# A change to a kernel

A Trainium2 kernel in Tile. Each change is traced through the code before it is run; then its result is given, and at the end why.

## The inputs

From the reference program:

~~~python
D_MODEL = 1024
BATCH = 1
SEQ = 512
DEPTH = 2
GRID_W = 64
CTX_LEN = 256
N_BRANCH = 3
N_MOD = 6
ATTN_HEADS = D_MODEL // 256
ATTN_HD = 64
ATTN_VD = 2 * ATTN_HD
ATTN_W = ATTN_HEADS * ATTN_VD
QBLOCK = 128
ROPE_BASE = 10000.0
ROPE_AXIS_DIM = ATTN_HD // 2
ROPE_FREQS = ROPE_AXIS_DIM // 2
LAMBDA_INIT_BASE = 0.8
LAMBDA_INIT_AMP = 0.6
LAMBDA_INIT_RATE = 0.3
POOL_WINDOWS = (2, 4, 8, 16)
POOL_GROUPS = len(POOL_WINDOWS)
POOL_W = D_MODEL // 2
POOL_GC = POOL_W // POOL_GROUPS
HYENA_W = D_MODEL // 2
HYENA_ORDER = 2
HYENA_SHORT = 3
HYENA_BANDS = 16
HYENA_EMB = 2 * HYENA_BANDS + 1
HYENA_FFN = 64
HYENA_FAST_DECAY = 0.3
HYENA_SLOW_DECAY = 1.5
HYENA_TARGET = 1e-2
FFN_HIDDEN = -(-(8 * D_MODEL) // (3 * 256)) * 256
Q0 = 0
K0 = Q0 + ATTN_W
V0 = K0 + ATTN_W
P0 = V0 + ATTN_W
H0 = P0 + POOL_W
G0 = H0 + (HYENA_ORDER + 1) * HYENA_W
IN_W = G0 + N_BRANCH * D_MODEL
EPS = 1e-6
kernel_name = 'hybrid_diffattn_pool_hyena_dit'
~~~

The reference program's inputs, by name, type and shape:

~~~text
x: float32 [1, 512, 1024]
c: float32 [1, 1024]
ctx: float32 [1, 256, 1024]
c_ctx: float32 [1024]
w_mod: float32 [2, 1024, 6144]
b_mod: float32 [2, 6144]
norm1_g: float32 [2, 1024]
norm2_g: float32 [2, 1024]
w_in: float32 [2, 1024, 6656]
lam_qk: float32 [2, 4, 64]
subln_g: float32 [2, 128]
w_attn_o: float32 [2, 512, 1024]
w_pool: float32 [2, 4, 128, 128]
pool_scale: float32 [2, 512]
w_pool_o: float32 [2, 512, 1024]
w_short: float32 [2, 3, 1536]
b_short: float32 [2, 1536]
hf_w1: float32 [2, 33, 64]
hf_b1: float32 [2, 64]
hf_freq1: float32 [2, 64]
hf_w2: float32 [2, 64, 64]
hf_b2: float32 [2, 64]
hf_freq2: float32 [2, 64]
hf_w3: float32 [2, 64, 2048]
hy_bias: float32 [2, 2, 512]
w_hy_o: float32 [2, 512, 1024]
w_out: float32 [2, 1024, 1024]
w_ffn_in: float32 [2, 1024, 5632]
w_ffn_out: float32 [2, 2816, 1024]
final_g: float32 [1024]
~~~

## The kernel

This version passes the check below. Parts that the changes do not touch are left out, as marked.

~~~python
import math
from contextlib import ExitStack
import numpy as np
import concourse.bass as bass
import concourse.tile as tile
from concourse import mybir
from concourse._compat import with_exitstack
F32 = mybir.dt.float32
F32R = mybir.dt.float32r
AF = mybir.ActivationFunctionType
ALU = mybir.AluOpType
AX = mybir.AxisListType
P = 128
D = 1024
L = 512
C = 256
T = L + C
KD = 8
FH = 22
HEADS = 4
EPS = 1e-6
WIN = (2, 4, 8, 16)
PADC = 8
MAGIC = 12582912.0
INV2PI = 0.15915494309189535
PI_LO = 3.1415925
C1 = 6.28125
C2 = 0.0019340515136718750
C3 = 1.2556660135463881e-06
R_N1, R_N2, R_BM, R_SUB, R_PS, R_WS, R_BS, R_HF = 0, 8, 16, 64, 65, 69, 105, 117
NCOL = 121
FFN_PARTS = (8, 7, 7)
GF = ((1, 1, 1, 4), (2, 2, 2, 4))
def constants():
    f = np.float32
    c = {}
    c["ident"] = np.eye(P, dtype=f)
    w = 2.0 * np.pi * (np.arange(P) + 0.5) / 256.0
    s = np.arange(P)
    ang = s[:, None] * w[None, :]
    c["dft"] = np.stack([np.cos(ang), -np.sin(ang)], 1).astype(f)
    ang = w[:, None] * (s[None, :] + 128)
    c["idft"] = np.stack([np.cos(ang) / 128.0, -np.sin(ang) / 128.0], 1).astype(f)
    sg = np.where(s % 2 == 0, 1.0, -1.0)
# ... lines 45 to 57 left out
    mx = math.log(1e-2) / 0.3
# ... lines 59 to 92 left out
def layouts(inp):
# ... lines 94 to 97 left out
    cols = np.empty((2, P, NCOL), np.float32)
# ... lines 99 to 106 left out
    d["cols"] = cols
    def tiles(w, n):
        k, m = w.shape[1] // P, w.shape[2] // n
        return np.ascontiguousarray(w.reshape(-1, k, P, m, n).transpose(0, 3, 2, 1, 4)).reshape(-1, m, P, k * n)
    d["w_mod_first"] = tiles(inp["w_mod"][0:1, :, 0:2 * D], P)
    d["w_in"] = tiles(inp["w_in"], P)
    d["w_out"] = tiles(inp["w_out"], P)
    d["w_ffn_in"] = tiles(inp["w_ffn_in"], P)
    d["w_ffn_out"] = tiles(inp["w_ffn_out"], P)
    for n in ("w_attn_o", "w_pool_o", "w_hy_o"):
        d[n] = tiles(inp[n], 2 * P)
    for n in ("w_mod", "lam_qk", "w_pool", "hf_w1", "hf_w2", "hf_w3", "hy_bias", "final_g"):
        d[n] = np.ascontiguousarray(inp[n])
    return d
@with_exitstack
def build(ctx: ExitStack, tc: tile.TileContext, io: dict, out: bass.AP, dbg=None):
    nc = tc.nc
    V, A, PE, SP = nc.vector, nc.scalar, nc.tensor, nc.sync
    cst = ctx.enter_context(tc.tile_pool(name="cst", bufs=1))
    sm = ctx.enter_context(tc.tile_pool(name="sm", bufs=4))
    wp = ctx.enter_context(tc.tile_pool(name="wp", bufs=2))
    keep = ctx.enter_context(tc.tile_pool(name="keep", bufs=1))
    dr = ctx.enter_context(tc.tile_pool(name="dr", bufs=1, space=bass.MemoryType.DRAM))
    uid = [0]
    def nm(s):
        uid[0] += 1
        return f"{s}{uid[0]}"
    ph = {}
    def phase(name, **tags):
        st = ExitStack()
        ph["pool"] = st.enter_context(tc.tile_pool(name=name, bufs=1, reuse_waits="tile"))
        ph["tags"] = tags
        return st
    def PT(tag, n, shape, dt=F32):
        size, cnt = ph["tags"][tag]
        assert int(np.prod(shape[1:])) * 4 <= size, (tag, n, shape)
        return ph["pool"].tile(shape, dt, tag=tag, name=nm(n), bufs=cnt)
    def TA(n, dt=F32R, shape=None):
        return keep.tile(shape or [P, T], dt, tag="a", name=nm(n), bufs=16)
    def TH(n, dt=F32):
        return keep.tile([P, T], dt, tag="h", name=nm(n), bufs=8)
    def TP(n, dt=F32, shape=None):
        return PT("p", n, shape or [P, min(ph["tags"]["p"][0] // 4, T)], dt)
    def TB(n, dt=F32, shape=None):
        return PT("b", n, shape or [P, 512], dt)
    def SM(n, w, bufs=4):
        return sm.tile([P, w], F32, tag=f"sm{w}x{bufs}", name=nm(n), bufs=bufs)
    def CT(n, shape, dt=F32):
        return cst.tile(shape, dt, tag=n, name=n)
    ps = {}
    def open_psum(layer):
        st = ExitStack()
        ps["pool"] = st.enter_context(tc.tile_pool(name=f"ps{layer}", bufs=4, space=bass.MemoryType.PSUM))
        ps["layer"] = layer
        return st
    def PX(n="x"):
        return ps["pool"].tile([P, 512], F32, tag="x", name=nm(n), bufs=4)
    LAT, CTX = (0, L), (L, C)
    HALF = ((0, 256), (256, 256))
    class Acc:
        def __init__(self, rng):
            self.rng = rng
            if ps["layer"] == 0:
                t = ps["pool"].tile([P, 1024], F32, tag="d", name=nm("d"), bufs=2)
# ... lines 171 to 173 left out
            else:
                t = ps["pool"].tile([P, 512], F32, tag="d", name=nm("d"), bufs=4)
                self.aps = [t[:, c:c + n] if c < L else PX("dx")[:, 0:n] for c, n in rng]
                self.whole = [(a, c, n) for a, (c, n) in zip(self.aps, rng)]
        def segs(self):
            return [(a, c, n) for a, (c, n) in zip(self.aps, self.rng)]
        def pieces(self):
            return self.whole
    def split_to(hi, lo, src):
        A.copy(hi, src)
        V.tensor_tensor(out=lo, in0=src, in1=hi.bitcast(F32), op=ALU.subtract)
    def units(src, K, mts, xs, rng, evict):
        per = 2 if K <= 4 else 1
        def step(m):
            n = K * per * P
            raw = wp.tile([P, 1024], F32, tag="wr", name=nm("wr"), bufs=3)
            SP.dma_start(out=raw[:, 0:n], in_=src(m))
            wh = wp.tile([P, 1024], F32R, tag="wh", name=nm("wh"), bufs=2)
            wl = wp.tile([P, 1024], F32R, tag="wl", name=nm("wl"), bufs=2)
            with tc.high_priority(offset=3000):
                split_to(wh[:, 0:n], wl[:, 0:n], raw[:, 0:n])
            x = xs() if callable(xs) else xs
            for j in range(per):
                acc = Acc(rng)
                for k in range(K):
                    for pi, (w, xi) in enumerate(((wh, 0), (wh, 1), (wl, 0))):
                        c0 = (k * per + j) * P
                        for o, c, nn in acc.segs():
                            PE.matmul(o, w[:, c0:c0 + P], x[k][xi][:, c:c + nn],
                                      start=(k == 0 and pi == 0), stop=(k == K - 1 and pi == 2))
                evict(m + j, acc)
        return [lambda m=m: step(m) for m in mts]
    def rstd(src, n, inv_n, name):
        t = SM(name + "t", n)
        V.tensor_scalar(out=t[:], in0=src, scalar1=inv_n, scalar2=EPS, op0=ALU.mult, op1=ALU.add)
# ... lines 209 to 213 left out
        V.tensor_tensor(out=q[:], in0=r[:], in1=r[:], op=ALU.mult)
        V.tensor_tensor(out=q[:], in0=q[:], in1=t[:], op=ALU.mult)
        V.tensor_scalar(out=q[:], in0=q[:], scalar1=-0.5, scalar2=1.5, op0=ALU.mult, op1=ALU.add)
        r2 = SM(name + "z", n)
        V.tensor_tensor(out=r2[:], in0=r[:], in1=q[:], op=ALU.mult)
# ... lines 219 to 227 left out
    def sumsq_add(st, hk, c0, n):
        cs = slice(c0, c0 + n)
        if c0 not in st:
            st[c0] = keep.tile([P, L], F32, tag="ssq", name=nm("ssq"), bufs=2)
            A.activation(st[c0][:, 0:n], hk[:, cs], AF.Square)
        else:
            sq = TB("sq")
            A.activation(sq[:, 0:n], hk[:, cs], AF.Square)
            V.tensor_tensor(out=st[c0][:, 0:n], in0=st[c0][:, 0:n], in1=sq[:, 0:n], op=ALU.add)
    def stats(src, n):
        o = PX("st")
        for j in range(n):
            PE.matmul(o[:, j:j + 1], src[:, j * P:(j + 1) * P], ones[:, 0:1], start=True, stop=True)
        return o[:, 0:n]
    def norm_range(hs, st, rng, g, sh, a):
        c0, n = rng
        s = 0 if c0 < L else 1
        r = rstd(stats(st[c0], n // P), n // P, 1.0 / D, "n")
        b = spread(r, 0, n // P)
        cs = slice(c0, c0 + n)
        for k in range(KD):
            if len(a) <= k:
                a.append((TA("ah"), TA("al")))
            hi, lo = a[k]
            t = TB("nt")
            V.scalar_tensor_tensor(out=t[:, 0:n], in0=hs[k][:, cs], scalar=g[s][:, k:k + 1], in1=b,
                                   op0=ALU.mult, op1=ALU.mult)
            A.activation(hi[:, cs], t[:, 0:n], AF.Identity, bias=sh[s][:, k:k + 1])
            V.scalar_tensor_tensor(out=lo[:, cs], in0=t[:, 0:n], scalar=sh[s][:, k:k + 1],
                                   in1=hi[:, cs].bitcast(F32), op0=ALU.add, op1=ALU.subtract)
    cols = [CT(f"cols{l}", [P, NCOL]) for l in range(2)]
    mods = [CT(f"mod{l}", [P, 48, 2]) for l in range(2)]
    cact = CT("cact", [P, 8, 2])
    def mod_first(n, tag):
        o = PX("mo")
        ov = o[:, 0:16].rearrange("p (m v) -> p m v", v=2)
        for m in range(8):
            src = io["w_mod_first"][0, n * 8 + m]
            if tag == "a":
                hv = [TA("wm", F32, [P, 512]) for _ in range(2)]
                for h in range(2):
                    SP.dma_start(out=hv[h][:], in_=src[:, h * 512:(h + 1) * 512])
                raw = [hv[k // 4][:, (k % 4) * P:(k % 4 + 1) * P] for k in range(8)]
            else:
                t = PT(tag, "wm", [P, 1024])
                SP.dma_start(out=t[:], in_=src)
                raw = [t[:, k * P:(k + 1) * P] for k in range(8)]
            for k in range(8):
                PE.matmul(ov[:, m, :], raw[k], cact[:, k, :], start=(k == 0), stop=(k == 7))
        for v in range(2):
            V.tensor_tensor(out=mods[0][:, n * 8:n * 8 + 8, v], in0=ov[:, :, v],
                            in1=cols[0][:, R_BM + n * 8:R_BM + n * 8 + 8], op=ALU.add)
    def mod_steps(l, n, nv):
        for hf in range(2):
            acc = [TB("ma") for _ in range(nv)]
            for k in range(8):
                raw = TB("mr")
                SP.dma_start(out=raw[:], in_=io["w_mod"][l][k * P:(k + 1) * P,
                                                           n * 1024 + hf * 512:n * 1024 + (hf + 1) * 512])
                for v in range(nv):
                    sc = cact[:, k, v:v + 1]
                    if k == 0:
                        V.tensor_scalar(out=acc[v][:], in0=raw[:], scalar1=sc, scalar2=None, op0=ALU.mult)
                    else:
                        V.scalar_tensor_tensor(out=acc[v][:], in0=raw[:], scalar=sc, in1=acc[v][:],
                                               op0=ALU.mult, op1=ALU.add)
                if k < 7:
                    yield False
            o = PX("mo")
            for v in range(nv):
                for m in range(4):
                    PE.matmul(o[:, v * 4 + m:v * 4 + m + 1], acc[v][:, m * P:(m + 1) * P], ones[:, 0:1],
                              start=True, stop=True)
            m0 = n * 8 + hf * 4
            for v in range(nv):
                V.tensor_tensor(out=mods[l][:, m0:m0 + 4, v], in0=o[:, v * 4:v * 4 + 4],
                                in1=cols[l][:, R_BM + m0:R_BM + m0 + 4], op=ALU.add)
            yield True
    background = []
    whole = [True]
    def pump(n=1):
        while n and background:
            try:
                whole[0] = next(background[0])
                n -= 1
            except StopIteration:
                background.pop(0)
    def settle():
        while not whole[0]:
            pump()
    def finish():
        while background:
            pump()
    def norm_cols(l, which, nv):
        sc = 1 if which == 0 else 4
        r = R_N1 if which == 0 else R_N2
        g, sh = [], []
        for v in range(nv):
            t = CT(f"g{l}{which}{v}", [P, 8])
            V.scalar_tensor_tensor(out=t[:], in0=mods[l][:, sc * 8:sc * 8 + 8, v], scalar=1.0,
                                   in1=cols[l][:, r:r + 8], op0=ALU.add, op1=ALU.mult)
            s = CT(f"s{l}{which}{v}", [P, 8])
            V.tensor_copy(s[:], mods[l][:, (sc - 1) * 8:sc * 8, v])
            g.append(t)
            sh.append(s)
        return g, sh
    HY0 = dict(fm=(3072, 4), mh=(3072, 2), b=(2048, 10), y=(4096, 4), w=(4096, 1), u=(6144, 2),
               kl=(14336, 1), kc=(6144, 1))
    HY1 = dict(fm=(2048, 4), mh=(2048, 2), b=(2048, 9), y=(4096, 4), w=(4096, 1), u=(6144, 2), kl=(14336, 2))
    psum = open_psum(0)
    pst = phase("hyena0", **HY0)
    SP.dma_start(out=cact[:], in_=io["cc"])
    SP.dma_start(out=cols[0][:], in_=io["cols"][0])
    ident = CT("ident", [P, P])
    SP.dma_start(out=ident[:], in_=io["ident"])
    ones = CT("ones", [P, P])
    V.memset(ones[:], 1.0)
    hs = [TH("h") for _ in range(KD)]
    for k in range(KD):
        SP.dma_start(out=hs[k][:], in_=io["ht"][k])
    A.activation(cact[:], cact[:], AF.Silu)
    mod_first(1, "a")
    dft = TB("dftraw")
    SP.dma_start(out=dft[:, 0:256], in_=io["dft"].rearrange("p r f -> p (r f)"))
    idft = CT("idft", [P, 2, P])
    SP.dma_start(out=idft[:], in_=io["idft"])
    sgn = CT("sgn", [P, 2])
    SP.dma_start(out=sgn[:], in_=io["sgn"])
    st = {}
    for k in range(KD):
        for c0, n in (LAT, CTX):
            sumsq_add(st, hs[k], c0, n)
    dfth, dftl, idfth, idftl = (CT(n, [P, 2, P], F32R) for n in ("dfth", "dftl", "idfth", "idftl"))
    split_to(dfth[:].rearrange("p r f -> p (r f)"), dftl[:].rearrange("p r f -> p (r f)"), dft[:, 0:256])
    split_to(idfth[:], idftl[:], idft[:])
    def sin_of(dst, src, b, f, n):
        w = src.shape[1]
        x, t = TB("sx")[:, 0:w], TB("sn")[:, 0:w]
        V.tensor_scalar(out=x, in0=src, scalar1=b, scalar2=f, op0=ALU.add, op1=ALU.mult)
        V.tensor_scalar(out=t, in0=x, scalar1=INV2PI, scalar2=MAGIC, op0=ALU.mult, op1=ALU.add)
        V.tensor_scalar(out=t, in0=t, scalar1=-MAGIC, scalar2=None, op0=ALU.add)
        for cc in (C1, C2, C3):
            V.scalar_tensor_tensor(out=x, in0=t, scalar=-cc, in1=x, op0=ALU.mult, op1=ALU.add)
        V.tensor_scalar(out=x, in0=x, scalar1=PI_LO, scalar2=-PI_LO, op0=ALU.min, op1=ALU.max)
        A.activation(dst, x, AF.Sin)
    def filter_mlp(l):
        W = T if l == 0 else L
        rng = [LAT, CTX] if l == 0 else [LAT]
        z = [PT("fm", "z", [P, W]) for _ in range(2)]
        for d in range(2):
            SP.dma_start(out=z[d][0:33, 0:W], in_=io["zt"][:, d, 0:W])
        w12 = TB("w12", shape=[P, 2, 64])
        SP.dma_start(out=w12[0:33, 0, :], in_=io["hf_w1"][l])
        SP.dma_start(out=w12[0:64, 1, :], in_=io["hf_w2"][l])
        SP.dma_start(out=w12[64:128, 1, :], in_=io["hf_w2"][l])
        cl = cols[l]
        acc = Acc(rng)
        for d in range(2):
            for o, c0, nn in acc.segs():
                PE.matmul(o[64 * d:64 * d + 64, :], w12[0:33, 0, :], z[d][0:33, c0:c0 + nn], start=True, stop=True)
        h1 = PT("fm", "fh1", [P, W])
        for i, (o, c0, nn) in enumerate(acc.segs()):
            sin_of(h1[:, c0:c0 + nn], o, cl[:, R_HF:R_HF + 1], cl[:, R_HF + 1:R_HF + 2], i)
        acc = Acc(rng)
        for d in range(2):
            rs = slice(64 * d, 64 * d + 64)
            for o, c0, nn in acc.segs():
                PE.matmul(o[rs, :], w12[rs, 1, :], h1[rs, c0:c0 + nn], start=True, stop=True)
        h2 = PT("fm", "fh2", [P, W])
        for i, (o, c0, nn) in enumerate(acc.segs()):
            sin_of(h2[:, c0:c0 + nn], o, cl[:, R_HF + 2:R_HF + 3], cl[:, R_HF + 3:R_HF + 4], i)
        hh, hl = PT("mh", "fhh", [P, W], F32R), PT("mh", "fhl", [P, W], F32R)
        split_to(hh[:, 0:W], hl[:, 0:W], h2[:, 0:W])
        raw = PT("y", "w3", [P, 2, 512])
        for d in range(2):
            SP.dma_start(out=raw[64 * d:64 * d + 64].rearrange("p o c -> p (o c)"),
                         in_=io["hf_w3"][l][:, d * 1024:(d + 1) * 1024])
        w3 = PT("w", "w3", [P, 2, 512])
        V.tensor_copy(w3[:], raw[:])
        return hh, hl, w3
    def w3_cols(mlp, cg):
        w = TB("w3s", F32R, [P, 2, 2, P])
        src = mlp[2][:, :, cg * P:(cg + 1) * P]
        A.copy(w[:, 0], src)
        V.tensor_tensor(out=w[:, 1], in0=src, in1=w[:, 0].bitcast(F32), op=ALU.subtract)
        return w
    def filters(l, mlp, cg, lat):
        hh, hl, _ = mlp
# ... lines 416 to 421 left out
        K = PT("kl" if lat else "kc", "K", [P, 2, nd, 2, P])
        acc = TB("fa", shape=[P, 2, 2, P])
        af = acc[:].rearrange("p b o c -> p (b o c)")
        pairs = [-4, -2, 2, 0] if lat else [-2, 0]
        G = {}
# ... lines 427 to 435 left out
        SP.dma_start(out=brow[:, 0, :].rearrange("q (o c) -> q o c", o=2), in_=io["hy_bias"][l:l + 1, :, cc])
# ... lines 437 to 519 left out
    class Conv:
        def __init__(self, l, mlp, cg, lat):
            self.l, self.mlp, self.cg, self.lat = l, mlp, cg, lat
            self.nb = 4 if lat else 2
            self.w = self.nb * P
            self.base = 0 if lat else L
            self.ready = False
        def filt(self):
            if not self.ready:
                self.K, self.rinv = filters(self.l, self.mlp, self.cg, self.lat)
                self.ready = True
        def start(self, v, x1, x2):
            nb, w = self.nb, self.w
            self.x2 = x2
            dg = TB("dgr", shape=[P, P])
            V.tensor_scalar(out=dg[:], in0=ident[:], scalar1=self.rinv[:, 0:1], scalar2=None, op0=ALU.mult)
            o, o2 = PX("vt"), PX("x1t")
            for b in range(nb):
                ts = slice(self.base + b * P, self.base + (b + 1) * P)
                PE.transpose(o[:, b * P:(b + 1) * P], v[:, ts], ident[:])
                PE.matmul(o2[:, b * P:(b + 1) * P], x1[:, ts], dg[:], start=True, stop=True)
            vh, vl = TB("vh", F32R), TB("vl", F32R)
            split_to(vh[:, 0:w], vl[:, 0:w], o[:, 0:w])
            self.xt = TB("x1s")
            A.copy(self.xt[:, 0:w], o2[:, 0:w])
            self.U = forward(vh, vl, nb)
        def first(self):
            self.y = spectral(self.K, 0, self.U, self.nb)
        def middle(self):
            nb, w, y = self.nb, self.w, self.y
            yh, yl = PT("y", "yh", [P, nb, 2, P], F32R), PT("y", "yl", [P, nb, 2, P], F32R)
            split_to(yh[:], yl[:], y[:])
            o = PX("zo")
            n = 0
            for r in range(2):
                for a, bb in ((idfth, yh), (idfth, yl), (idftl, yh)):
                    PE.matmul(o[:, 0:w], a[:, r, :], bb[:, :, r, :], start=(n == 0), stop=(n == 5))
                    n += 1
            z = TB("z")
            V.tensor_tensor(out=z[:, 0:w], in0=o[:, 0:w], in1=self.xt[:, 0:w], op=ALU.mult)
            zh, zl = TB("zh", F32R), TB("zl", F32R)
            split_to(zh[:, 0:w], zl[:, 0:w], z[:, 0:w])
            self.U = forward(zh, zl, nb)
        def second(self):
            nb, w = self.nb, self.w
            ds = slice(self.base, self.base + w)
            y = spectral(self.K, 1, self.U, nb)
            o = PX("yo")
            for i in range(nb):
                for r in range(2):
                    PE.matmul(o[:, i * P:(i + 1) * P], y[:, i, r, :], idft[:, r, :], start=(r == 0), stop=(r == 1))
            V.scalar_tensor_tensor(out=self.x2[:, ds], in0=o[:, 0:w], scalar=self.rinv[:, 1:2],
                                   in1=self.x2[:, ds], op0=ALU.mult, op1=ALU.mult)
    swap = list(range(16, 32)) + list(range(0, 16))
    def layer(l, hs, st, pst, mlp):
        last = l == 1
        cx = not last
        W = T if cx else L
        cl = cols[l]
        rng = [LAT, CTX] if cx else [LAT]
        cuts = [LAT, CTX] if cx else list(HALF)
        streams = [False, True] if cx else [True]
        win = lambda m: io["w_in"][l, m]
        convs = [Conv(l, mlp, cg, lat) for cg in range(4) for lat in streams]
        convs[0].filt()
        g1, s1 = norm_cols(l, 0, 2)
        a = []
        for r in (LAT, CTX):
            norm_range(hs, st, r, g1, s1, a)
        if l:
            hsp = dr.tile([KD, P, T], F32, name=f"hsp{l}")
            for k in range(KD):
                SP.dma_start(out=hsp[k, :, 0:W], in_=hs[k][:, 0:W])
        else:
            hsp = io["ht"]
            convs[1].filt()
        ysp = dr.tile([4, P, T], F32, name=f"ysp{l}")
        gsp = dr.tile([24, P, T], F32, name=f"gsp{l}")
        def gate(mt, acc):
            g = TP("gt") if "p" in ph["tags"] else TH("gt")
            for o, c0, nn in acc.pieces():
                A.activation(g[:, c0:c0 + nn], o, AF.Sigmoid)
            SP.dma_start(out=gsp[mt - 28, :, 0:W], in_=g[:, 0:W])
        gates = units(win, 8, range(28, 52), a, rng, gate)
        def fill(n):
            for _ in range(n):
                if gates:
                    gates.pop(0)()
        fm = {}
        def short(mt, acc):
            j = mt - 16
            y = TH("x2") if j >= 8 else PT("fm", "fm", [P, W])
            for o, c0, nn in acc.pieces():
                A.activation(y[:, c0:c0 + nn], o, AF.Identity, scale=cl[:, R_WS + 12 + j:R_WS + 13 + j],
                             bias=cl[:, R_BS + j:R_BS + j + 1])
            for tap, (a0, b0) in ((0, (1, 0)), (24, (0, 1))):
                for o, c0, nn in acc.segs():
                    V.scalar_tensor_tensor(out=y[:, c0 + a0:c0 + nn - b0], in0=o[:, b0:nn - a0],
                                           scalar=cl[:, R_WS + tap + j:R_WS + tap + j + 1],
                                           in1=y[:, c0 + a0:c0 + nn - b0], op0=ALU.mult, op1=ALU.add)
            fm[j] = y
        def hin(cg):
            for u in units(win, 8, [16 + cg, 20 + cg, 24 + cg], a, rng, short):
                u()
        hin(0)
        convs[0].start(fm[0], fm[4], fm[8])
        for i, u in enumerate(convs):
            nxt = convs[i + 1] if i + 1 < len(convs) else None
            u.first()
            fill(GF[l][0])
            u.middle()
            if nxt:
                nxt.filt()
                if nxt.cg != u.cg:
                    hin(nxt.cg)
                nxt.start(fm[nxt.cg], fm[4 + nxt.cg], fm[8 + nxt.cg])
            fill(GF[l][1])
            u.second()
            if nxt is None or nxt.cg != u.cg:
                SP.dma_start(out=ysp[u.cg, :, 0:W], in_=u.x2[:, 0:W])
            fill(GF[l][2])
        fill(len(gates) - GF[l][3])
        pst.close()
        pst = phase(f"att{l}", p=(3168, 20), b=(2048, 15))
        rope = [TB("rope") for _ in range(2)]
        for i in range(2):
            SP.dma_start(out=rope[i][:], in_=io["rope"][:, i, :])
        qkv = [{} for _ in range(HEADS)]
        def roped(mt, acc):
            hi, lo = TP("qh", F32R), TP("ql", F32R)
            segs = acc.segs()
            o = segs[0][0]
            sw, t1 = TB("sw"), TB("rt")
            V.stream_shuffle(out=sw[:], in_=o, mask=swap)
            V.tensor_tensor(out=sw[:], in0=sw[:], in1=rope[1][:], op=ALU.mult)
            V.tensor_tensor(out=t1[:], in0=o, in1=rope[0][:], op=ALU.mult)
            V.tensor_tensor(out=t1[:], in0=t1[:], in1=sw[:], op=ALU.add)
            split_to(hi[:, 0:L], lo[:, 0:L], t1[:])
            if len(segs) > 1:
                split_to(hi[:, L:T], lo[:, L:T], segs[1][0])
            qkv[mt % 4]["q" if mt < 4 else "k"] = (hi, lo)
        def vtok(mt, acc):
            vf = TP("vf")
            for o, c0, nn in acc.pieces():
                A.copy(vf[:, c0:c0 + nn], o)
            hi, lo = TP("vth", F32R), TP("vtl", F32R)
            for j0, n in ((0, 4), (4, 2)):
                o = PX("vtp")
                for j in range(n):
                    PE.transpose(o[:, j * P:(j + 1) * P], vf[:, (j0 + j) * P:(j0 + j + 1) * P], ident[:])
                split_to(hi[:, j0 * P:(j0 + n) * P], lo[:, j0 * P:(j0 + n) * P], o[:, 0:n * P])
            qkv[mt % 4]["v"] = (hi, lo)
        def qkv_units(h):
            return (units(win, 8, [h], a, rng, roped) + units(win, 8, [4 + h], a, [LAT, CTX], roped)
                    + units(win, 8, [8 + h], a, [LAT, CTX], vtok))
        def weights(h, q0, lat):
            (qh, ql), (kh, kl) = qkv[h]["q"], qkv[h]["k"]
            qs = slice(q0, q0 + P)
            sl = [PX("s"), PX("s")] if lat else None
            if ps["layer"] == 0:
                sct = ps["pool"].tile([P, 2, 512], F32, tag="d", name=nm("sc"), bufs=2)
                scs = [sct[:, m, 0:256] for m in range(2)]
            else:
                scs = [ps["pool"].tile([P, 512], F32, tag="d", name=nm("sc"), bufs=4)[:, 0:256] for _ in range(2)]
            for m in range(2):
                rs = slice(64 * m, 64 * m + 64)
                for pi, (x, y) in enumerate(((qh, kh), (qh, kl), (ql, kh))):
                    kw = dict(start=(pi == 0), stop=(pi == 2))
                    if lat:
                        PE.matmul(sl[m][:], x[rs, qs], y[rs, 0:L], **kw)
                    PE.matmul(scs[m], x[rs, qs], y[rs, L:T], **kw)
            mx = SM("mx", 8, bufs=6)
            for m in range(2):
                V.tensor_reduce(out=mx[:, m:m + 1], in_=scs[m], axis=AX.X, op=ALU.max)
            if lat:
                for m in range(2):
                    V.tensor_reduce(out=mx[:, 2 + m:3 + m], in_=sl[m][:], axis=AX.X, op=ALU.max)
                V.tensor_tensor(out=mx[:, 0:2], in0=mx[:, 0:2], in1=mx[:, 2:4], op=ALU.max)
            V.tensor_scalar(out=mx[:, 4:6], in0=mx[:, 0:2], scalar1=-0.125, scalar2=None, op0=ALU.mult)
            su = SM("su", 8, bufs=6)
            ec = TB("ec")
            el = []
            for m in range(2):
                A.activation(ec[:, m * 256:m * 256 + 256], scs[m], AF.Exp, scale=0.125, bias=mx[:, 4 + m:5 + m],
                             accum_out=su[:, m:m + 1])
                if lat:
                    e = TB("el")
                    A.activation(e[:], sl[m][:], AF.Exp, scale=0.125, bias=mx[:, 4 + m:5 + m],
                                 accum_out=su[:, 2 + m:3 + m])
                    el.append(e)
            if lat:
                V.tensor_tensor(out=su[:, 0:2], in0=su[:, 0:2], in1=su[:, 2:4], op=ALU.add)
            V.reciprocal(su[:, 4:6], su[:, 0:2])
            V.tensor_tensor(out=su[:, 6:7], in0=su[:, 5:6], in1=nlam[:, l:l + 1], op=ALU.mult)
            aw = TP("aw")
            for e0, e1, c0, nn in (([(el[0][:], el[1][:], 0, L)] if lat else [])
                                   + [(ec[:, 0:256], ec[:, 256:512], L, C)]):
                A.activation(aw[:, c0:c0 + nn], e0, AF.Copy, scale=su[:, 4:5])
                V.scalar_tensor_tensor(out=aw[:, c0:c0 + nn], in0=e1, scalar=su[:, 6:7],
                                       in1=aw[:, c0:c0 + nn], op0=ALU.mult, op1=ALU.add)
            return aw
        def values(h, aws, lat, ot):
            nq = len(aws)
            q0 = 0 if lat else L
            vh, vl = qkv[h]["v"]
            kts = list(range(6)) if lat else [4, 5]
            ats = []
            for kt in kts:
                o = PX("at")
                for i in range(nq):
                    PE.transpose(o[:, i * P:(i + 1) * P], aws[i][:, kt * P:(kt + 1) * P], ident[:])
                ah, al = TB("ath", F32R), TB("atl", F32R)
                split_to(ah[:, 0:nq * P], al[:, 0:nq * P], o[:, 0:nq * P])
                ats.append((ah, al))
            o = PX("av")
            n = 0
            for kt, (ah, al) in zip(kts, ats):
                ks = slice(kt * P, (kt + 1) * P)
                for x, y in ((vh, ah), (vh, al), (vl, ah)):
                    PE.matmul(o[:, 0:nq * P], x[:, ks], y[:, 0:nq * P], start=(n == 0),
                              stop=(n == 3 * len(kts) - 1))
                    n += 1
            A.copy(ot[:, q0:q0 + nq * P], o[:, 0:nq * P])
        def subnorm(ot):
            sq = TP("osq")
            A.activation(sq[:, 0:W], ot[:, 0:W], AF.Square)
            nt = W // P
            r = rstd(stats(sq, nt), nt, 1.0 / P, "o")
            for c0, n in rng:
                b = spread(r, c0 // P, n // P)
                cs = slice(c0, c0 + n)
                V.scalar_tensor_tensor(out=ot[:, cs], in0=ot[:, cs], scalar=subg[:, l:l + 1], in1=b,
                                       op0=ALU.mult, op1=ALU.mult)
        LP = PADC + L + PADC
        PB = LP + C + PADC
        mixed = []
        def pool(mt, acc):
            g = mt - 12
            u = TP("pu", shape=[P, PB])
# ... lines 759 to 795 left out
            mixed.append(mx)
        if cx:
            for n in (2, 3, 4):
                background.append(mod_steps(0, n, 2))
        oraw = []
        for u in qkv_units(0):
            u()
        for h in range(HEADS):
            dense = units(win, 8, [12 + h], a, rng, pool)
            dense += qkv_units(h + 1) if h + 1 < HEADS else gates
            def fill(n):
                for _ in range(n):
                    if dense:
                        dense.pop(0)()
                        pump(2)
            ot = TH("ot")
            aws = []
            for i in range(4):
                aws.append(weights(h, i * P, True))
                if i != 2:
                    fill(1)
            values(h, aws, True, ot)
            if cx:
                aws = [weights(h, L + i * P, False) for i in range(2)]
                values(h, aws, False, ot)
            fill(9)
            subnorm(ot)
            oraw.append(ot)
        settle()
        pst.close()
        pw = T if cx else L
        pst = phase(f"mrg{l}", p=(4 * pw, 26 if cx else 38), b=(2048, 6))
        def split_all(ts):
            res = []
            for t in ts:
                hi, lo = TP("sh", F32R), TP("sl", F32R)
                split_to(hi[:, 0:W], lo[:, 0:W], t[:, 0:W])
                res.append((hi, lo))
            return res
        mg = {}
# ... lines 836 to 841 left out
        def ev_p(d, acc):
            mg[d] = gated(8 + d, acc)
        def ev_a(d, acc):
            g = gated(d, acc)
            V.tensor_tensor(out=mg[d][:, 0:W], in0=mg[d][:, 0:W], in1=g[:, 0:W], op=ALU.add)
# ... lines 847 to 868 left out
        pst = phase(f"ffn{l}", p=(4 * pw, 23 if cx else 32), b=(2048, 12))
        h2 = {}
        st2 = {}
        def ev_out(d, acc):
            for o, c0, nn in acc.segs():
                if d not in h2:
                    h2[d] = TH("h")
                    SP.dma_start(out=h2[d][:, 0:W], in_=hsp[d, :, 0:W])
                cs = slice(c0, c0 + nn)
                s = 0 if c0 < L else 1
                V.scalar_tensor_tensor(out=h2[d][:, cs], in0=o, scalar=mods[l][:, 16 + d, s:s + 1],
                                       in1=h2[d][:, cs], op0=ALU.mult, op1=ALU.add)
                sumsq_add(st2, h2[d], c0, nn)
        g2, s2 = norm_cols(l, 1, 1 if last else 2)
        a = []
        for r in cuts:
            for u in units(lambda m: io["w_out"][l, m], 8, range(8), [ms[d] for d in range(8)], [r], ev_out):
                u()
            norm_range([h2[d] for d in range(8)], st2, r, g2, s2, a)
        hs = [h2[d] for d in range(8)]
        if cx:
            background.append(mod_steps(0, 5, 2))
            for n in range(6):
                background.append(mod_steps(1, n, 2 if n < 2 else 1))
        f0 = 0
        st3 = {}
        sg, hid = {}, {}
        def ev_gate(f, acc):
            if f not in sg:
                sg[f] = TP("si")
            for o, c0, nn in acc.pieces():
                A.activation(sg[f][:, c0:c0 + nn], o, AF.Silu)
        def ev_up(mt, acc):
            f = mt - FH
            if f not in hid:
                hid[f] = (TP("hh", F32R), TP("hl", F32R))
            hi, lo = hid[f]
            for o, c0, nn in acc.pieces():
                cs = slice(c0, c0 + nn)
                V.tensor_tensor(out=sg[f][:, cs], in0=o, in1=sg[f][:, cs], op=ALU.mult)
                split_to(hi[:, cs], lo[:, cs], sg[f][:, cs])
        def ffn_in(f, r):
            wsrc = lambda m: io["w_ffn_in"][l, m]
            for u in units(wsrc, 8, [f], a, r, ev_gate) + units(wsrc, 8, [FH + f], a, r, ev_up):
                u()
                pump(2)
        for pi, n in enumerate(FFN_PARTS):
            final = pi == len(FFN_PARTS) - 1
            fs = list(range(f0, f0 + n))
            if pi == 0:
                for r in cuts:
                    for f in fs[:2]:
                        ffn_in(f, [r])
                fs = fs[2:]
            for f in fs:
                ffn_in(f, rng)
            def ev_h(d, acc):
                for o, c0, nn in acc.segs():
                    cs = slice(c0, c0 + nn)
                    s = 0 if c0 < L else 1
                    V.scalar_tensor_tensor(out=hs[d][:, cs], in0=o, scalar=mods[l][:, 40 + d, s:s + 1],
                                           in1=hs[d][:, cs], op0=ALU.mult, op1=ALU.add)
                    if final:
                        sumsq_add(st3, hs[d], c0, nn)
            for r in ([[c] for c in cuts] if final else [rng]):
                for u in units(lambda m: io["w_ffn_out"][l, m][:, f0 * P:(f0 + n) * P], n, range(8),
                               [hid[f] for f in range(f0, f0 + n)], r, ev_h):
                    u()
                    pump(2)
                if final and last:
                    finish_out(hs, st3, r[0])
            f0 += n
        finish()
        pst.close()
        return hs, st3
    gb = []
    def finish_out(hs, st, r):
        c0, n = r
        if not gb:
            for i in range(2):
                gb.append(TB("gb"))
                SP.dma_start(out=gb[i][:], in_=io["final_g"][i * 512:(i + 1) * 512].partition_broadcast(P))
        rr = rstd(stats(st[c0], n // P), n // P, 1.0 / D, "f")
        for j in range(n // P):
            for hf in range(2):
                o = PX("fo")
                for k in range(4):
                    PE.transpose(o[:, k * P:(k + 1) * P], hs[hf * 4 + k][:, c0 + j * P:c0 + (j + 1) * P], ident[:])
                t = TB("fo")
                V.scalar_tensor_tensor(out=t[:], in0=o[:], scalar=rr[:, j:j + 1],
                                       in1=gb[hf][:], op0=ALU.mult, op1=ALU.mult)
                SP.dma_start(out=out[0, c0 + j * P:c0 + (j + 1) * P, hf * 512:(hf + 1) * 512], in_=t[:])
    mlp = filter_mlp(0)
    mod_first(0, "y")
    edge = CT("edge", [P, 4, 2, 8])
    SP.dma_start(out=edge[:], in_=io["edge"].rearrange("p (g s i) -> p g s i", g=4, s=2))
    SP.dma_start(out=cols[1][:], in_=io["cols"][1])
    lrow = TB("lrow", shape=[1, 2, 4, 64])
    SP.dma_start(out=lrow[:], in_=io["lam_qk"].rearrange("(o l) q d -> o l q d", o=1))
    lam_p = TB("lamp", shape=[1, 4, 64])
    lr = lrow[:].rearrange("o l (a b) d -> o (l a) b d", b=2)
    V.tensor_tensor(out=lam_p[:], in0=lr[:, :, 0, :], in1=lr[:, :, 1, :], op=ALU.mult)
    lam_s = CT("lams", [1, 8])
    V.tensor_reduce(out=lam_s[:, 0:4], in_=lam_p[:], axis=AX.X, op=ALU.add)
    A.activation(lam_s[:, 4:8], lam_s[:, 0:4], AF.Exp)
    lam_init = [0.8 - 0.6 * math.exp(-0.3 * l) for l in range(2)]
    lam_d = CT("lamd", [1, 2])
    for l in range(2):
        V.tensor_tensor(out=lam_d[:, l:l + 1], in0=lam_s[:, 4 + 2 * l:5 + 2 * l],
                        in1=lam_s[:, 5 + 2 * l:6 + 2 * l], op=ALU.subtract)
        V.tensor_scalar(out=lam_d[:, l:l + 1], in0=lam_d[:, l:l + 1], scalar1=lam_init[l], scalar2=-1.0,
                        op0=ALU.add, op1=ALU.mult)
    o = PX("lm")
    PE.matmul(o[:, 0:2], ones[0:1, :], lam_d[:], start=True, stop=True)
    nlam = CT("nlam", [P, 2])
    V.tensor_copy(nlam[:], o[:, 0:2])
    subg = CT("subg", [P, 2])
    for l in range(2):
        V.tensor_scalar(out=subg[:, l:l + 1], in0=cols[l][:, R_SUB:R_SUB + 1],
                        scalar1=1.0 - lam_init[l], scalar2=None, op0=ALU.mult)
    hs, st = layer(0, hs, st, pst, mlp)
    psum.close()
    psum = open_psum(1)
    pst = phase("hyena1", **HY1)
    mlp = filter_mlp(1)
    layer(1, hs, st, pst, mlp)
    psum.close()
_OUT = (1, L, D)
def kernel(**inputs):
    import concourse.bacc as bacc
    from concourse.bass_utils import run_bass_kernel_spmd
    nc = bacc.Bacc("TRN2", target_bir_lowering=False, num_devices=1)
    arrays, io = {}, {}
    data = layouts({n: np.asarray(a) for n, a in inputs.items()})
    data.update(constants())
    for n, a in data.items():
        arrays[f"in_{n}_dram"] = a
        io[n] = nc.dram_tensor(f"in_{n}_dram", a.shape, mybir.dt.from_np(a.dtype), kind="ExternalInput").ap()
    out = nc.dram_tensor("out_0_dram", _OUT, F32, kind="ExternalOutput").ap()
    with tile.TileContext(nc) as tc:
        build(tc, io, out)
    r = run_bass_kernel_spmd(nc, [arrays], core_ids=[0])
    return r.results[0]["out_0_dram"]
~~~

## The check

Each version is built for the chip and then run in the instruction-level simulator with its race detector on. The run must end, and the outputs must be finite and agree with the reference within bounds. A version can fail by a data race, a semaphore race, a deadlock, NaN or inf, wrong values, a read of memory that it has not written, or a refusal by the build. The simulator fills memory that was never written with NaN and refuses most reads of bytes that still belong to an earlier tile. Tile gives a tile its slot at its first write; tiles of one tag take their slots in the order in which the code first writes them, while other ready work may be reordered; a deadlock over slots is found when the kernel is built.

## Change 1, to the kernel above

~~~diff
--- before.py
+++ after.py
@@ -30,7 +30,7 @@
 R_N1, R_N2, R_BM, R_SUB, R_PS, R_WS, R_BS, R_HF = 0, 8, 16, 64, 65, 69, 105, 117
 NCOL = 121
 FFN_PARTS = (8, 7, 7)
-GF = ((1, 1, 1, 4), (2, 2, 2, 4))
+GF = (((1, 1, 0), (0, 1, 1)) * 3 + ((1, 1, 1), (1, 2, 2)), ((2, 1, 2), (2, 1, 2), (2, 1, 2), (2, 2, 2)))
 def constants():
     f = np.float32
     c = {}
@@ -121,7 +121,7 @@
 @with_exitstack
 def build(ctx: ExitStack, tc: tile.TileContext, io: dict, out: bass.AP, dbg=None):
     nc = tc.nc
-    V, A, PE, SP = nc.vector, nc.scalar, nc.tensor, nc.sync
+    V, A, PE, SP, G = nc.vector, nc.scalar, nc.tensor, nc.sync, nc.gpsimd
     cst = ctx.enter_context(tc.tile_pool(name="cst", bufs=1))
     sm = ctx.enter_context(tc.tile_pool(name="sm", bufs=4))
     wp = ctx.enter_context(tc.tile_pool(name="wp", bufs=2))
@@ -258,25 +258,46 @@
     cols = [CT(f"cols{l}", [P, NCOL]) for l in range(2)]
     mods = [CT(f"mod{l}", [P, 48, 2]) for l in range(2)]
     cact = CT("cact", [P, 8, 2])
-    def mod_first(n, tag):
+    def mods_first():
         o = PX("mo")
         ov = o[:, 0:16].rearrange("p (m v) -> p m v", v=2)
-        for m in range(8):
-            src = io["w_mod_first"][0, n * 8 + m]
-            if tag == "a":
-                hv = [TA("wm", F32, [P, 512]) for _ in range(2)]
+        acc = [[TB("ma") for _ in range(2)] for _ in range(2)]
+        tiles, rows = [], []
+        for i in range(8):
+            hv = [TA("wm", F32, [P, 512]) for _ in range(2)]
+            for h in range(2):
+                SP.dma_start(out=hv[h][:], in_=io["w_mod_first"][0, 8 + i, :, h * 512:(h + 1) * 512])
+            tiles.append(hv)
+            if i < 4:
+                t = PT("y", "wm", [P, 1024])
+            elif i < 7:
+                t = wp.tile([P, 1024], F32, tag="wr", name=nm("wr"), bufs=3)
+            else:
+                t = PT("u", "wm", [P, 1024])
+            SP.dma_start(out=t[:], in_=io["w_mod"][0][i * P:(i + 1) * P, 0:1024])
+            rows.append(t)
+        for i in range(8):
+            for k in range(8):
+                PE.matmul(ov[:, i, :], tiles[i][k // 4][:, (k % 4) * P:(k % 4 + 1) * P], cact[:, k, :],
+                          start=(k == 0), stop=(k == 7))
+            for v in range(2):
                 for h in range(2):
-                    SP.dma_start(out=hv[h][:], in_=src[:, h * 512:(h + 1) * 512])
-                raw = [hv[k // 4][:, (k % 4) * P:(k % 4 + 1) * P] for k in range(8)]
-            else:
-                t = PT(tag, "wm", [P, 1024])
-                SP.dma_start(out=t[:], in_=src)
-                raw = [t[:, k * P:(k + 1) * P] for k in range(8)]
-            for k in range(8):
-                PE.matmul(ov[:, m, :], raw[k], cact[:, k, :], start=(k == 0), stop=(k == 7))
+                    src = rows[i][:, h * 512:(h + 1) * 512]
+                    if i == 0:
+                        V.tensor_scalar(out=acc[v][h][:], in0=src, scalar1=cact[:, i, v:v + 1], scalar2=None,
+                                        op0=ALU.mult)
+                    else:
+                        V.scalar_tensor_tensor(out=acc[v][h][:], in0=src, scalar=cact[:, i, v:v + 1],
+                                               in1=acc[v][h][:], op0=ALU.mult, op1=ALU.add)
         for v in range(2):
-            V.tensor_tensor(out=mods[0][:, n * 8:n * 8 + 8, v], in0=ov[:, :, v],
-                            in1=cols[0][:, R_BM + n * 8:R_BM + n * 8 + 8], op=ALU.add)
+            for m in range(8):
+                PE.matmul(o[:, 16 + v * 8 + m:17 + v * 8 + m], acc[v][m // 4][:, (m % 4) * P:(m % 4 + 1) * P],
+                          ones[:, 0:1], start=True, stop=True)
+        for v in range(2):
+            V.tensor_tensor(out=mods[0][:, 8:16, v], in0=ov[:, :, v], in1=cols[0][:, R_BM + 8:R_BM + 16],
+                            op=ALU.add)
+            V.tensor_tensor(out=mods[0][:, 0:8, v], in0=o[:, 16 + v * 8:24 + v * 8],
+                            in1=cols[0][:, R_BM:R_BM + 8], op=ALU.add)
     def mod_steps(l, n, nv):
         for hf in range(2):
             acc = [TB("ma") for _ in range(nv)]
@@ -323,10 +344,10 @@
         r = R_N1 if which == 0 else R_N2
         g, sh = [], []
         for v in range(nv):
-            t = CT(f"g{l}{which}{v}", [P, 8])
+            t = CT(nm(f"g{l}{which}{v}"), [P, 8])
             V.scalar_tensor_tensor(out=t[:], in0=mods[l][:, sc * 8:sc * 8 + 8, v], scalar=1.0,
                                    in1=cols[l][:, r:r + 8], op0=ALU.add, op1=ALU.mult)
-            s = CT(f"s{l}{which}{v}", [P, 8])
+            s = CT(nm(f"s{l}{which}{v}"), [P, 8])
             V.tensor_copy(s[:], mods[l][:, (sc - 1) * 8:sc * 8, v])
             g.append(t)
             sh.append(s)
@@ -346,7 +367,6 @@
     for k in range(KD):
         SP.dma_start(out=hs[k][:], in_=io["ht"][k])
     A.activation(cact[:], cact[:], AF.Silu)
-    mod_first(1, "a")
     dft = TB("dftraw")
     SP.dma_start(out=dft[:, 0:256], in_=io["dft"].rearrange("p r f -> p (r f)"))
     idft = CT("idft", [P, 2, P])
@@ -571,7 +591,7 @@
             V.scalar_tensor_tensor(out=self.x2[:, ds], in0=o[:, 0:w], scalar=self.rinv[:, 1:2],
                                    in1=self.x2[:, ds], op0=ALU.mult, op1=ALU.mult)
     swap = list(range(16, 32)) + list(range(0, 16))
-    def layer(l, hs, st, pst, mlp):
+    def layer(l, a, hs, pst, mlp, conv):
         last = l == 1
         cx = not last
         W = T if cx else L
@@ -581,18 +601,13 @@
         streams = [False, True] if cx else [True]
         win = lambda m: io["w_in"][l, m]
         convs = [Conv(l, mlp, cg, lat) for cg in range(4) for lat in streams]
-        convs[0].filt()
-        g1, s1 = norm_cols(l, 0, 2)
-        a = []
-        for r in (LAT, CTX):
-            norm_range(hs, st, r, g1, s1, a)
+        convs[0] = conv
         if l:
             hsp = dr.tile([KD, P, T], F32, name=f"hsp{l}")
             for k in range(KD):
                 SP.dma_start(out=hsp[k, :, 0:W], in_=hs[k][:, 0:W])
         else:
             hsp = io["ht"]
-            convs[1].filt()
         ysp = dr.tile([4, P, T], F32, name=f"ysp{l}")
         gsp = dr.tile([24, P, T], F32, name=f"gsp{l}")
         def gate(mt, acc):
@@ -626,27 +641,29 @@
         for i, u in enumerate(convs):
             nxt = convs[i + 1] if i + 1 < len(convs) else None
             u.first()
-            fill(GF[l][0])
+            fill(GF[l][i][0])
             u.middle()
             if nxt:
                 nxt.filt()
                 if nxt.cg != u.cg:
                     hin(nxt.cg)
                 nxt.start(fm[nxt.cg], fm[4 + nxt.cg], fm[8 + nxt.cg])
-            fill(GF[l][1])
+            fill(GF[l][i][1])
             u.second()
             if nxt is None or nxt.cg != u.cg:
                 SP.dma_start(out=ysp[u.cg, :, 0:W], in_=u.x2[:, 0:W])
-            fill(GF[l][2])
-        fill(len(gates) - GF[l][3])
+            fill(GF[l][i][2])
         pst.close()
         pst = phase(f"att{l}", p=(3168, 20), b=(2048, 15))
         rope = [TB("rope") for _ in range(2)]
         for i in range(2):
             SP.dma_start(out=rope[i][:], in_=io["rope"][:, i, :])
         qkv = [{} for _ in range(HEADS)]
+        qz = [[TP("qz", F32R) for _ in range(2)] for _ in range(2)]
+        for m in range(2):
+            for t in qz[m]:
+                G.memset(t[64 - 64 * m:128 - 64 * m, :].bitcast(F32), 0.0)
         def roped(mt, acc):
-            hi, lo = TP("qh", F32R), TP("ql", F32R)
             segs = acc.segs()
             o = segs[0][0]
             sw, t1 = TB("sw"), TB("rt")
@@ -654,10 +671,17 @@
             V.tensor_tensor(out=sw[:], in0=sw[:], in1=rope[1][:], op=ALU.mult)
             V.tensor_tensor(out=t1[:], in0=o, in1=rope[0][:], op=ALU.mult)
             V.tensor_tensor(out=t1[:], in0=t1[:], in1=sw[:], op=ALU.add)
-            split_to(hi[:, 0:L], lo[:, 0:L], t1[:])
-            if len(segs) > 1:
-                split_to(hi[:, L:T], lo[:, L:T], segs[1][0])
-            qkv[mt % 4]["q" if mt < 4 else "k"] = (hi, lo)
+            src = [(t1, 0, L)] + ([(segs[1][0], L, C)] if len(segs) > 1 else [])
+            if mt < 4:
+                for t, c0, n in src:
+                    for m in range(2):
+                        rs = slice(64 * m, 64 * m + 64)
+                        split_to(qz[m][0][rs, c0:c0 + n], qz[m][1][rs, c0:c0 + n], t[rs, 0:n])
+            else:
+                hi, lo = TP("kh", F32R), TP("kl", F32R)
+                for t, c0, n in src:
+                    split_to(hi[:, c0:c0 + n], lo[:, c0:c0 + n], t[:, 0:n])
+                qkv[mt % 4]["k"] = (hi, lo)
         def vtok(mt, acc):
             vf = TP("vf")
             for o, c0, nn in acc.pieces():
@@ -670,27 +694,23 @@
                 split_to(hi[:, j0 * P:(j0 + n) * P], lo[:, j0 * P:(j0 + n) * P], o[:, 0:n * P])
             qkv[mt % 4]["v"] = (hi, lo)
         def qkv_units(h):
-            return (units(win, 8, [h], a, rng, roped) + units(win, 8, [4 + h], a, [LAT, CTX], roped)
-                    + units(win, 8, [8 + h], a, [LAT, CTX], vtok))
+            return (units(win, 8, [8 + h], a, [LAT, CTX], vtok) + units(win, 8, [4 + h], a, [LAT, CTX], roped)
+                    + units(win, 8, [h], a, rng, roped))
         def weights(h, q0, lat):
-            (qh, ql), (kh, kl) = qkv[h]["q"], qkv[h]["k"]
+            kh, kl = qkv[h]["k"]
             qs = slice(q0, q0 + P)
             sl = [PX("s"), PX("s")] if lat else None
-            if ps["layer"] == 0:
-                sct = ps["pool"].tile([P, 2, 512], F32, tag="d", name=nm("sc"), bufs=2)
-                scs = [sct[:, m, 0:256] for m in range(2)]
-            else:
-                scs = [ps["pool"].tile([P, 512], F32, tag="d", name=nm("sc"), bufs=4)[:, 0:256] for _ in range(2)]
+            sct = PX("sc")
+            scs = [sct[:, m * 256:m * 256 + 256] for m in range(2)]
             for m in range(2):
-                rs = slice(64 * m, 64 * m + 64)
+                qh, ql = qz[m]
                 for pi, (x, y) in enumerate(((qh, kh), (qh, kl), (ql, kh))):
                     kw = dict(start=(pi == 0), stop=(pi == 2))
                     if lat:
-                        PE.matmul(sl[m][:], x[rs, qs], y[rs, 0:L], **kw)
-                    PE.matmul(scs[m], x[rs, qs], y[rs, L:T], **kw)
+                        PE.matmul(sl[m][:], x[:, qs], y[:, 0:L], **kw)
+                    PE.matmul(scs[m], x[:, qs], y[:, L:T], **kw)
             mx = SM("mx", 8, bufs=6)
-            for m in range(2):
-                V.tensor_reduce(out=mx[:, m:m + 1], in_=scs[m], axis=AX.X, op=ALU.max)
+            V.tensor_reduce(out=mx[:, 0:2], in_=sct[:].rearrange("p (m k) -> p m k", m=2), axis=AX.X, op=ALU.max)
             if lat:
                 for m in range(2):
                     V.tensor_reduce(out=mx[:, 2 + m:3 + m], in_=sl[m][:], axis=AX.X, op=ALU.max)
@@ -807,18 +827,18 @@
                 for _ in range(n):
                     if dense:
                         dense.pop(0)()
-                        pump(2)
+                        pump(3)
             ot = TH("ot")
             aws = []
             for i in range(4):
                 aws.append(weights(h, i * P, True))
-                if i != 2:
+                if i < 3:
                     fill(1)
+            awc = [weights(h, L + i * P, False) for i in range(2)] if cx else None
+            fill(9)
             values(h, aws, True, ot)
             if cx:
-                aws = [weights(h, L + i * P, False) for i in range(2)]
-                values(h, aws, False, ot)
-            fill(9)
+                values(h, awc, False, ot)
             subnorm(ot)
             oraw.append(ot)
         settle()
@@ -881,6 +901,7 @@
                 sumsq_add(st2, h2[d], c0, nn)
         g2, s2 = norm_cols(l, 1, 1 if last else 2)
         a = []
+        nxt = []
         for r in cuts:
             for u in units(lambda m: io["w_out"][l, m], 8, range(8), [ms[d] for d in range(8)], [r], ev_out):
                 u()
@@ -907,18 +928,18 @@
                 cs = slice(c0, c0 + nn)
                 V.tensor_tensor(out=sg[f][:, cs], in0=o, in1=sg[f][:, cs], op=ALU.mult)
                 split_to(hi[:, cs], lo[:, cs], sg[f][:, cs])
-        def ffn_in(f, r):
+        def ffn_in(f, r, n=2):
             wsrc = lambda m: io["w_ffn_in"][l, m]
             for u in units(wsrc, 8, [f], a, r, ev_gate) + units(wsrc, 8, [FH + f], a, r, ev_up):
                 u()
-                pump(2)
+                pump(n)
         for pi, n in enumerate(FFN_PARTS):
             final = pi == len(FFN_PARTS) - 1
             fs = list(range(f0, f0 + n))
             if pi == 0:
                 for r in cuts:
                     for f in fs[:2]:
-                        ffn_in(f, [r])
+                        ffn_in(f, [r], 0)
                 fs = fs[2:]
             for f in fs:
                 ffn_in(f, rng)
@@ -930,6 +951,8 @@
                                            in1=hs[d][:, cs], op0=ALU.mult, op1=ALU.add)
                     if final:
                         sumsq_add(st3, hs[d], c0, nn)
+            if final:
+                finish()
             for r in ([[c] for c in cuts] if final else [rng]):
                 for u in units(lambda m: io["w_ffn_out"][l, m][:, f0 * P:(f0 + n) * P], n, range(8),
                                [hid[f] for f in range(f0, f0 + n)], r, ev_h):
@@ -937,10 +960,11 @@
                     pump(2)
                 if final and last:
                     finish_out(hs, st3, r[0])
+                elif final and r[0] == LAT:
+                    norm_range(hs, st3, LAT, *norm_cols(1, 0, 2), nxt)
             f0 += n
-        finish()
         pst.close()
-        return hs, st3
+        return hs, st3, nxt
     gb = []
     def finish_out(hs, st, r):
         c0, n = r
@@ -959,7 +983,9 @@
                                        in1=gb[hf][:], op0=ALU.mult, op1=ALU.mult)
                 SP.dma_start(out=out[0, c0 + j * P:c0 + (j + 1) * P, hf * 512:(hf + 1) * 512], in_=t[:])
     mlp = filter_mlp(0)
-    mod_first(0, "y")
+    conv = Conv(0, mlp, 0, False)
+    conv.filt()
+    mods_first()
     edge = CT("edge", [P, 4, 2, 8])
     SP.dma_start(out=edge[:], in_=io["edge"].rearrange("p (g s i) -> p g s i", g=4, s=2))
     SP.dma_start(out=cols[1][:], in_=io["cols"][1])
@@ -986,12 +1012,20 @@
     for l in range(2):
         V.tensor_scalar(out=subg[:, l:l + 1], in0=cols[l][:, R_SUB:R_SUB + 1],
                         scalar1=1.0 - lam_init[l], scalar2=None, op0=ALU.mult)
-    hs, st = layer(0, hs, st, pst, mlp)
+    g1, s1 = norm_cols(0, 0, 2)
+    a0 = []
+    for r in (LAT, CTX):
+        norm_range(hs, st, r, g1, s1, a0)
+    hs, st, a1 = layer(0, a0, hs, pst, mlp, conv)
     psum.close()
     psum = open_psum(1)
     pst = phase("hyena1", **HY1)
     mlp = filter_mlp(1)
-    layer(1, hs, st, pst, mlp)
+    conv = Conv(1, mlp, 0, True)
+    conv.filt()
+    g1, s1 = norm_cols(1, 0, 2)
+    norm_range(hs, st, CTX, g1, s1, a1)
+    layer(1, a1, hs, pst, mlp, conv)
     psum.close()
 _OUT = (1, L, D)
 def kernel(**inputs):
~~~

### Trace

1. Hunks in order.
- `GF` becomes per-conv triples, and `G = nc.gpsimd` is named.
- `mods_first` replaces both `mod_first` calls. It uses tag "a" (16), "y" (4), "wr" (3), "u" (1), four "ma" in "b", and one PX bank.
- `norm_cols` names go through `nm`.
- `layer` takes `a` and `conv`; the filt and norm move to its callers.
- The conv loop indexes `GF[l][i]`.
- Attention gets four `qz` tiles (tag "p"), a GpSimd memset, full-K matmuls, and `sct` in one PX bank. The unit order becomes v, k, q, and `values` comes after `fill(9)`. The pump count is 3.
- The FFN pumps 0 in its first units, moves `finish()` earlier, and normalises layer 1's LAT range into `nxt`.

2. GF. Layer 0 has 8 convs, and the tuple has 6+2 = 8 triples. Their sum is 3·4+3+5 = 20, so 4 of 24 gates remain. Layer 1 has 4 convs with 5+5+5+6 = 21, so 3 remain. Are the leftovers run? At h=3 `dense` is one pool unit plus `gates`, 5 or 4 entries. Three `fill(1)` and `fill(9)` pop them all. `gate` takes `TP("gt")` because "p" is in the attention tags, so `gsp` is complete.

3. `mods_first`, the values. `w_mod_first[0, 8+i]` is column tile 8+i with row blocks k along its free axis. `hv[k // 4]` at `(k % 4) * P` is block k, for i=0, 4 and 7 alike. The other half sums `w_mod` rows `i*P:(i+1)*P` times `cact[:, i, v]`. The ones matmul then adds over partitions, giving columns 16+v*8+m, at most 31. Both land in `mods[0]` with the matching `cols` bias.

4. Does the shared bank break accumulation? The Trainium skill's PSUM page says a first matmul clears the written-bits of the whole bank per quadrant, but not the data. Each i-group finishes its k=7 before the next starts, and the single-matmul columns come last. PE writes to one tensor keep queue order, so no open group is cleared.

5. `mods_first`, the slots. Sixteen "a" tiles fill the tag, and their matmuls need only `cact`. The rows need 4 "y", 3 "wr" and 1 "u" (4096 ≤ 6144). Their readers are V ops whose four accumulators fit in the 10 "b" slots. Earlier "y" holders (the raw w3) are released by `V.tensor_copy(w3[:], raw[:])`, issued before. `a0` follows and reuses the "a" slots after these matmuls. No later instruction is needed to free an earlier tile.

6. Moved filter. `Conv(0, mlp, 0, False)` matches `streams = [False, True]`, and `Conv(1, mlp, 0, True)` matches `[True]`. `convs[1].filt()` for layer 0 now runs at `nxt.filt()` after conv 0's middle, using "kl", while conv 0 holds "kc". That is the pairing conv 2 and conv 3 already have. The body of `filters` is partly left out, but its arguments and phase are unchanged.

7. Who writes `qz`? Tiles are [P, 768] (792 capped by T). For m=0 the memset covers partitions 64:128 and the split covers 0:64; for m=1 the reverse. In layer 0 both column ranges are written. In layer 1 only 0:512 are, and `qs` stays below 512 there. So no stationary column is unwritten. GpSimd writes SBUF, which it may, and the split's two SBUF inputs start at the same partition. With zeros in the other half, K=128 gives the same 64-row product. The memset writes through an F32 bitcast into a tile that matmul reads as F32R. Zero needs no rounding, yet whether a builder check objects to that producer is something the Trainium skill does not say.

8. Is `qz` overwritten too soon? For head 0, fill after i=0 runs pool, after i=1 `vtok(1)`, after i=2 k(1). Then come weights i=3 and both CTX weights, and `fill(9)` runs q(1). The overwrite is issued after all of head 0's score matmuls, and Tile orders the write after those reads. Head 2 is the same; at head 3 there is no q unit. k and v are separate tiles in `qkv[h]`, so the later `values(h, ...)` still reads head h.

9. Score bank. `scs` are columns 0:256 and 256:512 of `sct`. The m=1 start clears the bits of m=0, whose third matmul is already earlier in PE order, and its data stays. The reduce over `"p (m k) -> p m k"` gives [P,2] into `mx[:, 0:2]`. ScalarE's exp waits on that through `mx`, so the two engines do not read the bank together. Three PX slots of 4 are held; earlier PX holders need nothing from these.

10. Tag "p" (20). In code order, at most at `fill(9)`: qz 4, k and v of h 4, aw 6, k and v of h+1 4, total 18; with `osq` at most 19. At head 3: 4+4+6 plus 4 gates is 18. `vf` comes with at most two aw live, and pool's scratch with one aw. Pool is partly left out, but 11 slots are free beside 4+4+1. It fits.

11. Tag "b" (15) in `values`. Rope 2, a live `ma` pair 2, twelve ath/atl make 16. Is that a cycle? "av" needs an x slot after the sixth "at" tile. With 11 b slots five tiles pairs fit, leaving at most the sixth "at" waiting for its `al`. "av" then gets a bank, its first matmuls read kt=0 and free two slots. It closes without needing the background.

12. Pumps. Layer 0 attention has 4+4+4+5 = 17 pops, 51 steps, against 3·16 = 48; the last yield is True, so `settle` ends. In the FFN the first eight units pump nothing; the next 12 pump 24, above the 16 that `mod_steps(0,5,2)` needs before `ev_h` reads `mods[0]` columns 40 on. Up to the final part the steps are 24+16+28+16+28 = 112 = 7·16, and `finish()` exhausts the rest.

13. Early LAT norm. `norm_cols(1, 0, 2)` reads `mods[1]` columns 0:16, all issued by `finish()`. `st3[0]` is complete after the LAT units. The 16 "a" tiles of the FFN had their last read in `ffn_in`, before this. `nxt` shadows the loop variable only after that loop ended. CTX is added later to the same tiles through `len(a) <= k`, from `st[512]`, before `layer(1, ...)`. The fresh `nm` names avoid reusing constant tiles; four more of 32 bytes are small.

14. `hs` is read by the CTX norm and the `hsp` store before x2 or gt claim tag "h". `ssq` holds two tiles, st3's pair, freed before layer 1's st2.

15. No fault was found. The riskiest new access is the reused `qz`, closed by the unit order with q last and `if i < 3: fill(1)`. The remaining doubt is the builder's view of the bitcast memset. The forecast is a pass.

Verdict before the run: it passes the check (chance of passing: 80 in 100).

### Result

The version passed the check.

## Why change 1 passed

A near version deadlocked:

~~~text
DeadlockException: Deadlock detected!
Tile wm99_366 (needed by I-367, InstDMACopy from kernel.py::277) is waiting for a slot of tag 'w' of pool 'hyena0' (bufs=1); all of that tag's slots are held by w344_230.
Tile wh166_764 (needed by I-766, InstTensorCopy from kernel.py::183) is waiting for a slot of tag 'wh' of pool 'wp' (bufs=2); all of that tag's slots are held by wh156_642, wh161_703.
Tile wr305_1338 (needed by I-1339, InstDMACopy from kernel.py::190) is waiting for a slot of tag 'wr' of pool 'wp' (bufs=3); all of that tag's slots are held by wr165_762, wr183_860, wr252_1128.
[cut]
~~~

From that version to this one:

~~~diff
--- before.py
+++ after.py
@@ -274,5 +274,5 @@
                 t = wp.tile([P, 1024], F32, tag="wr", name=nm("wr"), bufs=3)
             else:
-                t = PT("w", "wm", [P, 1024])
+                t = PT("u", "wm", [P, 1024])
             SP.dma_start(out=t[:], in_=io["w_mod"][0][i * P:(i + 1) * P, 0:1024])
             rows.append(t)
~~~

The closest place to a break is the eighth row of `mods_first`, `t = PT("u", "wm", [P, 1024])`. It needs 4096 bytes; "u" in `HY0` is `(6144, 2)`. In the printed lines its readers are V operations on `cact` and the `ma` tiles, so its release waits for nothing later, and no printed line takes "u" before it. `forward`, which supplies `self.U`, is left out, but `Conv.start` calls it only after the norm.

The near version took "w", `(4096, 1)`. The message names the holder, w344_230: `nm` appends a counter, and "w3" with the count 44 is `w3 = PT("w", "w3", [P, 2, 512])`, the only other tile of that tag in the printed lines. `w3_cols` reads it for each `cg`, so it lives until the last group's filters. The row's DMA waits for that release. Without row 7, `mods[0][:, 0:8, v]` is never written; `norm_cols(0, 0, 2)` copies those columns to `s1`, `norm_range` needs `s1` for `a0`, and `hin` needs `a0`. Later filters cannot run ahead: "kl" and "kc" have one slot each, and their K is read by `spectral`, which needs the U that follows `hin`. The cycle closes. The wh and wr lines are likely units queued behind it.

The deciding rule comes from the message and the code: when all of a tag's slots are held, a tile gets one only when a holder's last use can finish first. The earlier kernel's second call, `mod_first(0, "y")`, used a four-slot tag.

On a chip. No chip run of this version is shown, and a pass in the simulator leaves that open.

The trace in hindsight. The forecast was right. Step 5 decided it: it places the row in "u" and finds that no later instruction must free an earlier tile. It did not name the one-slot "w" held by w3, the neighbouring trap.

Step 7 is partly false: "the split's two SBUF inputs" holds for `t1` only; for the context range `in0` is `segs[1][0]`, a PSUM operand, leaving one SBUF input.

The recounts hold: 20 and 21 gates, 51 against 48 steps, 112 FFN steps. The pass settles step 7's doubt about the bitcast memset at the builder. Steps 5, 6 and 10 rest partly on left-out `filters` and `pool`.

To carry over. When early work borrows a slot from a phase's tag, find the tag's current holder and its last reader, and check that this reader does not depend on the borrowed tile's result.
